# A change to a kernel

A Trainium2 kernel in raw Bass. Each change is traced through the code before it is run; then its result is given, and at the end why.

## The inputs

From the reference program:

~~~python
D_MODEL = 2048
BATCH = 1
SEQ = 256
DEPTH = 2
GRID_W = 64
CTX_LEN = 256
HEAD_DIM = 128
N_Q_HEADS = 8
N_KV_HEADS = 2
Q_PER_KV = N_Q_HEADS // N_KV_HEADS
ATTN_W = N_Q_HEADS * HEAD_DIM
KV_W = N_KV_HEADS * HEAD_DIM
Q_BLOCK = 128
ATTN_SCALE = HEAD_DIM ** -0.5
ROPE_THETA = 10000.0
AXIS_DIM = HEAD_DIM // 2
N_FREQ = AXIS_DIM // 2
CONV_CH = 1024
CONV_WIDTH = 31
CHUNK = 128
SGU_W = D_MODEL
SGU_GROUPS = 8
SGU_GW = SGU_W // SGU_GROUPS
EV_SPLITS = [KV_W, 2 * KV_W, 2 * KV_W + ATTN_W, 2 * KV_W + 2 * ATTN_W,
             2 * KV_W + 2 * ATTN_W + 2 * CONV_CH]
EV_IN = 2 * KV_W + 2 * ATTN_W + 3 * CONV_CH
EV_MIX = ATTN_W + CONV_CH
OD_IN = 3 * SGU_W
N_EVEN = (DEPTH + 1) // 2
N_ODD = DEPTH // 2
EPS = 1e-6
_first_inputs = first_inputs
_narrow_inputs = first_inputs
DEPTH_2 = 1
ATTN_HEADS = 8
ATTN_HEAD_DIM = 128
ATTN_WIDTH = ATTN_HEADS * ATTN_HEAD_DIM
SSM_WIDTH = D_MODEL // 4
SSM_GROUP = 16
SSM_GROUPS = SSM_WIDTH // SSM_GROUP
SSM_STATE = 64
DT_MIN = 1e-3
def setup_inputs(seed=0):
    out = dict(first_inputs(seed))
    for name, value in second_inputs(seed + 1).items():
        if name != "x":
            out[name + "_2"] = value
    return out
def setup_inputs(seed=0):
    import zlib
    import numpy as np
    out = dict(_drawn_inputs(seed))
    spreads = {}
    factors = {'b_ada_2': 8.0,
     'norm1_w_2': 8.0,
     'b_forget_2': 8.0,
     'q_norm_w_2': 8.0,
     'k_norm_w_2': 8.0,
     'ssm_A_re_2': 64.0,
     'ssm_A_im_2': 64.0,
     'ssm_log_dt_2': 64.0,
     'ssm_B_re_2': 64.0,
     'ssm_B_im_2': 64.0,
     'ssm_C_re_2': 64.0,
     'ssm_C_im_2': 64.0,
     'ssm_D_2': 8.0,
     'w_glu_2': 8.0,
     'b_glu_2': 8.0,
     'w_ssm_up_2': 3.148,
     'norm2_w_2': 8.0,
     'w_peer_q_2': 4.836,
     'peer_sub_keys_2': 4.858,
     'peer_u_2': 5.439,
     'peer_v_2': 4.847}
    for name, (base, spread) in spreads.items():
        noise = np.random.default_rng([zlib.crc32(name.encode()), seed]).standard_normal(out[name].shape)
        drawn = base * np.exp(spread * noise) if base else spread * noise
        out[name] = __import__('jax').numpy.asarray(drawn.astype(out[name].dtype))
    for name, factor in factors.items():
        out[name] = (out[name] * factor).astype(out[name].dtype)
    return out
~~~

## The kernel

This version passes the check below. Parts that the changes do not touch are left out, as marked.

~~~python
from contextlib import ExitStack
import concourse.bass as bass
from concourse import mybir
from concourse.alu_op_type import AluOpType as ALU
import numpy as np
F32 = mybir.dt.float32
U32 = mybir.dt.uint32
ACT = mybir.ActivationFunctionType
AX = mybir.AxisListType.X
P = 128
TOK = 256
D = 2048
DT = D // P
EPS = 1e-6
CHUNK = 2048
SLOTS = 4
HEADS = 8
HD = 128
# ... lines 19 to 35 left out
LATE_FROM = 104
FREED = 32
# ... lines 38 to 43 stand in the diff
HALF = D // 2
NEG = -1e30
# ... lines 46 to 59 left out
CHUNK0, UNIT0 = {}, {}
_c = _u = 0
for _n, _k, _g in STREAM:
    CHUNK0[_n], UNIT0[_n] = _c, _u
# ... lines 64 to 74 left out
COLUMNS_ON_PE = [1, 4, 6, 9, 12, 14]
# ... lines 76 to 90 left out
    stream, first = MIDDLE[name]
    return UNIT0[stream] + first
def middle_chunk(name):
    stream, first = MIDDLE[name]
# ... lines 95 to 173 left out
def build(nc, xT, ctxT, consts, conds, conds_by_row, vecs, weights, first, ada, keysT, wsT, bs, peer_u, v_rows, v_blocks, out):
    x_kept = nc.dram_tensor("x_kept", (P, 2 * D), F32).ap()
    with ExitStack() as ctx:
# ... lines 177 to 183 left out
        proj = sb("proj", [P, 48, TOK])
        ring = sb("ring", [P, SLOTS, CHUNK])
        ring_at = nc.sbuf_base - 4 * SLOTS * CHUNK
# ... lines 187 to 192 stand in the diff
        mods = sb("mods", [P, 14 * 16])
        gs = sb("gs", [P, 16])
        gs2 = sb("gs2", [P, 16])
        rstd = sb("rstd", [P, TOK])
        small = sb("small", [P, 192])
        powers = sb("powers", [P, 8, 2, 16])
        seeds = sb("seeds", [P, 2, 16, 16])
# ... lines 200 to 205 stand in the diff
        B7 = ctx.enter_context(nc.psum_tensor("B7", [P, 512], F32))
        O = [B6, B7]
# ... lines 208 to 210 left out
        def V(name):
            a, w = VEC[name]
            return vec[:, a:a + w]
        def mod(name):
            return mods[:, 16 * MOD[name]:16 * MOD[name] + 16]
        def flat(ap):
            return ap.rearrange("p a b -> p (a b)")
# ... lines 218 to 221 left out
        ident, ones = C("ident"), C("ones")
# ... lines 223 to 238 left out
        eps = small[:, 8:9]
        var2 = att[:, 1536:1792]
        cum, bias_left = att[0:16, 1024:1280], att[0:16, 1280:1536]
        f_min, f_exp_row = att[0:16, 1536:1792], att[0:16, 1792:2048]
        part_sums, f_parts = att[:, 1792:2048], att[:, 1024:1280]
# ... lines 244 to 252 left out
        middle_in = {"od": (h, half_sums), "gates": (h, gate_sums), "gates_late": (h, gate_sums),
                     "od_out": (proj[:, 16:32, :], sums_at(0)), "w_out": (proj[:, 0:16, :], sums_at(16))}
        late_squares = flat(proj[:, 32:48, :])
        def weight_sums(name, i):
# ... lines 257 to 262 stand in the diff
        v_tok = [flat(proj[:, 8 * tk:8 * tk + 8, :]) for tk in range(2)]
        v_sums, v_mean, v_std = small[:, 176:184], small[:, 184:186], small[:, 186:188]
# ... lines 265 to 301 left out
        w_in = [sem(f"w_in{s}") for s in range(SLOTS)]
        ada_in = [sem(f"ada_in{s}") for s in range(FIRST_SLOTS)]
        unit_done, unit_evac = sem("unit_done"), sem("unit_evac")
# ... lines 305 to 307 left out
        sum_in, sum_done, std_ready = sem("sum_in"), sem("sum_done"), sem("std_ready")
        folded, var_in = sem("folded"), sem("var_in")
        group_sums, group_sums_kept = sem("group_sums"), sem("group_sums_kept")
        h_scaled, h_ready, hc_ready = sem("h_scaled"), sem("h_ready"), sem("hc_ready")
# ... lines 312 to 328 left out
        g3_done, g3_ready = sem("g3_done"), sem("g3_ready")
# ... lines 330 to 349 left out
        def _(sp):
# ... lines 351 to 390 left out
            for i, (part, tk) in enumerate(((0, 0), (1, 0), (1, 1), (0, 1))):
                sp.wait_ge(out_ready, i + 1)
                sp.dma_start(out[tk * P:(tk + 1) * P, part * HALF:(part + 1) * HALF],
                             x_tok[:, tk * D + part * HALF:tk * D + (part + 1) * HALF]).then_inc(stored, 16)
            sp.wait_ge(stored, 64)
        @block.gpsimd
        def _(pool):
            pool.wait_ge(x_in[0], 16)
            halves = C("halves").unsqueeze(1).unsqueeze(3).to_broadcast([P, 16, 2, 16])
            def expand(dst, name):
                columns = V(name).rearrange("p (a c) -> p a c", a=16)
                return nc.gpsimd.tensor_tensor(dst.rearrange("p (a h c) -> p a h c", a=16, h=2),
                                               columns.unsqueeze(2).to_broadcast([P, 16, 2, 16]), halves, ALU.mult)
# ... lines 404 to 414 stand in the diff
                if n == ADA0 + 16 * 7 + SLOTS:
                    expand_b()
# ... lines 417 to 419 left out
                elif n >= FIRST_SLOTS:
                    t, part = (n - FIRST_SLOTS) // 2, n % 2
                    if t in COLUMNS_ON_PE:
                        pool.wait_ge(group_sums, COLUMNS_ON_PE.index(t) + 1)
# ... lines 424 to 427 left out
                if n == FIRST_SLOTS - 2:
                    pool.wait_ge(sum_done, 1)
                pool.dma_start(ada_at(n), ada[n]).then_inc(ada_in[ada_slot(n)], 16)
            pool.wait_ge(ada_used, ADA_USED0 + 16 * len(ADA))
            for n in range(2 * NSLOT):
# ... lines 433 to 435 left out
                if before is None and n >= EARLY:
                    pool.wait_ge(unit_done, NUNIT - SLOTS + 1 + RING_ROWS.index(ROW_SLOT[n]))
# ... lines 438 to 456 left out
        def _(pe):
            unit_bank = lambda u: G[u % 2]
# ... lines 459 to 469 left out
            def dense(name, rhss, k=DT, first=0, count=None, fresh=None, coming=None, bank_free=False):
                per = len(rhss)
                n = dict((a, b) for a, b, _ in STREAM)[name]
                count = n if count is None else count
                c0, u0 = CHUNK0[name] + first, UNIT0[name] + first * per
                def chunk(j, i):
                    c = c0 + j
                    pe.wait_ge(w_in[c % SLOTS], 16 * (c // SLOTS + 1) + 16 * i)
                    for e in range(per):
                        u = u0 + j * per + e
                        if u >= 2 and not bank_free:
                            pe.wait_ge(unit_evac, u - 1 + i * SLOTS * per)
                        unit(c % SLOTS, e * k * P if per * k == DT else 0, k, rhss[e], u, unit_bank(u),
                             fresh if j == 0 and e == 0 else None, coming if j == 0 and e == 0 else None)
                whole = count // SLOTS
                if whole >= 2 and u0 >= 2 and (SLOTS * per) % 2 == 0:
                    with pe.Fori(0, whole) as i:
                        for j in range(SLOTS):
                            chunk(j, i)
                    for j in range(whole * SLOTS, count):
                        chunk(j, 0)
                else:
                    for j in range(count):
                        chunk(j, 0)
            def last_unit(name, rhs, sums_within):
                c, u = CHUNK0[name] + DT - 1, UNIT0[name] + DT - 1
                pe.wait_ge(w_in[c % SLOTS], 16 * (c // SLOTS + 1))
                pe.wait_ge(unit_evac, u - 1)
                for t in range(DT):
                    if t == DT // 2:
                        sums_within()
# ... lines 501 to 518 stand in the diff
                    if t % (at_a_time or n) == 0:
                        sums[0] += 1
                        pe.wait_ge(sum_in, sums[0])
                    mm = nc.tensor.matmul(bank[:, 0:TOK], lhsT=ones, rhs=src[:, t * TOK:(t + 1) * TOK],
                                          start=(t == 0), stop=(t == n - 1))
                mm.then_inc(sum_done, 1)
            def sum_piece(t, n, added, squares):
                sums[0] += 1
                pe.wait_ge(sum_in, sums[0])
                if n == 4:
                    at = t * P if added is att else t * TOK
                    return nc.tensor.matmul(B7[:, 0:TOK], lhsT=ones, rhs=added[:, at:at + TOK], start=(t == 0), stop=False)
                for e in range(t, t + n):
# ... lines 532 to 546 stand in the diff
                    c = e % 4
                    mm = nc.tensor.matmul(B6[32 * c:32 * c + 32, 0:TOK], lhsT=gs2[:, e:e + 1].to_broadcast([P, 32]),
                                          rhs=late_squares[:, e * TOK:(e + 1) * TOK],
# ... lines 550 to 557 stand in the diff
                pe.wait_ge(head_sq, heads_n[0])
                for i in range(2):
# ... lines 560 to 696 left out
            def ez_and_mean():
                ez(6)
                pe.wait_ge(unit_evac, UNIT0["ez"] + 7)
                feature_sum(flat(proj[:, 8:16, :]), CONV_T, bank=G[1])
            def ez_after_mean():
                pe.wait_ge(sum_in, sums[0] + 1)
                ez(8)
            def zb_and_variance():
                zb(2)
                pe.wait_ge(unit_evac, UNIT0["ez"] + 9)
                feature_sum(flat(proj[:, 16:24, :]), CONV_T, bank=G[1])
            def zb_after_variance():
                pe.wait_ge(std_ready, 3)
                zb(3)
            attention(0, 4, lambda hh: proj[:, hh, :], lambda hh: kv_keys[:, hh // 4, :],
                      lambda hh, kt: vtok[:, kt * 256 + (hh // 4) * P:kt * 256 + (hh // 4 + 1) * P],
                      sq[:, 2048:3072], False,
                      {0: lambda: ez(4, 2), 1: ez_and_mean, 2: lambda: ez(7), 3: ez_after_mean, 4: zb_and_variance,
# ... lines 715 to 721 stand in the diff
                w11, _, w21, w22 = [ring[:, c % SLOTS, 512 * j:512 * (j + 1)] for j in range(4)]
                t1, t2, t3, t4 = weight_sums(name, i)
                products = ((rhs[:, k, 0:P], w11), (rhs[:, 8 + k, 0:P], w21), (s2[:, k, :], t2), (s3[:, k, :], t3),
                            (s1[:, k, :], t1), (s4[:, k, :], w22), (rhs[:, 8 + k, P:2 * P], t4))
                pe.wait_ge(w_in[c % SLOTS], 16 * (c // SLOTS + 1))
# ... lines 727 to 734 left out
                mm.then_inc(unit_done, 1)
            def middle_by_sevens(name):
                rhs, sums = middle_in[name]
                stream, first = MIDDLE[name]
                u = middle_unit(name)
                for k in range(8):
                    waits = {}
                    if k == 0:
                        waits = {2: ((halves_made, HALVES_MADE[name]),), 6: ((unit_evac, u),)}
                        if name == "gates_late":
                            waits[0] = ((unit_evac, u - 2),)
                    by_sevens(name, rhs, sums, middle_banks[name], middle_chunk(name) + k, k, k, waits)
# ... lines 747 to 749 left out
                for f in range(8):
                    for tk in range(2):
                        mm = nc.tensor.transpose(M[:, f * TOK + tk * P:f * TOK + (tk + 1) * P],
# ... lines 753 to 763 stand in the diff
                for k in range(8):
                    i = 8 * part + k
# ... lines 766 to 768 left out
                    elif k == 0:
                        waits = {6: ((unit_evac, UNIT0["wv"]),)}
                    by_sevens("wv", h, half_sums, seven_banks, CHUNK0["wv"] + i, i, k, waits)
# ... lines 772 to 800 left out
            middle_by_sevens("od_out")
            residual_sums(0)
            dense("od_out", [proj[:, 16:32, :]], first=14, count=1)
# ... lines 804 to 812 stand in the diff
                                      start=(t < 4), stop=(t >= DT - 4))
            mm.then_inc(group_sums, 1)
            def fold_forget():
                pe.wait_ge(group_sums_kept, len(COLUMNS_ON_PE) + 2)
                nc.tensor.matmul(B7[0:16, TOK:2 * TOK], lhsT=C("fold"), rhs=f_parts, start=True, stop=True).then_inc(folded, 1)
# ... lines 818 to 881 left out
            pe.wait_ge(unit_evac, UNIT0["v2"] + 8)
# ... lines 883 to 896 left out
            dense("gates", [h], first=22, count=2)
            dense("w_out", [proj[:, 0:16, :]], first=0, count=4,
# ... lines 899 to 912 stand in the diff
                if n >= 2:
                    pe.wait_ge(ht_copied, n - 1)
# ... lines 915 to 918 left out
            def key_scores(r):
                if r == 0:
                    pe.wait_ge(keys_in, 16)
                pe.wait_ge(unit_evac, UNIT0["peer_q"] + r + 1)
                if r >= 2:
                    pe.wait_ge(sc_copied, r - 1)
                for half in range(2):
# ... lines 926 to 936 stand in the diff
                if r > 2:
                    key_scores(r - 1)
# ... lines 939 to 947 left out
            def turn_coefs(tk):
                pe.wait_ge(coef_ready, tk + 1)
                nc.tensor.transpose(turned_coefs[tk], dots[:, 1, tk, :], ident).then_inc(turned, 1)
# ... lines 951 to 1044 left out
        def _(act):
            def leave(u, dst, func, i=0, per=0, scale=1.0, bias=0.0):
                act.wait_ge(unit_done, u + 1 + i)
                nc.scalar.activation(dst, G[u % 2][:, 0:TOK], func, bias=bias, scale=scale).then_inc(unit_evac, 1)
            def leave_many(u0, tile0, n, func):
                if n >= 8:
                    with act.Fori(0, n // 4) as i:
                        for j in range(4):
                            leave(u0 + j, flat(proj[:, :, :])[:, bass.ds((tile0 + j) * TOK + i * (4 * TOK), TOK)], func, i=4 * i)
                else:
                    for j in range(n):
                        leave(u0 + j, proj[:, tile0 + j, :], func)
            def leave_gated(u0, gate, tiles_=range(DT)):
                for n in tiles_:
                    leave(u0 + n, h[:, n, :], ACT.Identity, scale=gate[:, n:n + 1])
            def leave_middle(name, dst, func, gate=None):
                act.wait_ge(mid_turned, TURNED[name])
                first = MIDDLE[name][1]
                for f in range(first, first + 8):
                    nc.scalar.activation(dst[:, f, :], M[:, (f - first) * TOK:(f - first + 1) * TOK], func,
                                         scale=1.0 if gate is None else gate[:, f:f + 1]).then_inc(unit_evac, 1)
# ... lines 1066 to 1072 stand in the diff
                act.wait_ge(sum_done, sums[0])
                nc.scalar.activation(rstd[:, :], bank[:, 0:TOK], ACT.Sqrt, bias=eps, scale=1.0 / n).then_inc(std_ready, 1)
# ... lines 1075 to 1081 stand in the diff
                            act.wait_ge(shift_done, tiles_on_dve_before(t) + 1)
                    nc.scalar.activation(h[:, t, :], h[:, t, :], ACT.Identity, bias=shift[:, t:t + 1],
                                         scale=gs[:, t:t + 1]).then_inc(h_ready, 1)
                    if t in after:
                        after[t]()
# ... lines 1087 to 1092 stand in the diff
                act.wait_ge(head_sums, hn[0])
                used = slice(0, 16 * n)
                nc.scalar.activation(head_rows[used, row, :], (B6 if row else M)[used, 0:TOK], ACT.Sqrt,
                                     bias=eps[used, :], scale=1.0 / HD).then_inc(head_std, 1)
            def softmax_steps(base, nk, pt, scale, between={}):
                w = nk * P
                def exps(hh):
# ... lines 1100 to 1102 left out
                    for qt in range(2):
                        src = M[:, qt * w:(qt + 1) * w] if nk == 4 else att[:, qt * w:(qt + 1) * w]
                        nc.scalar.activation(att[:, qt * w:(qt + 1) * w], src, ACT.Exp, bias=small[:, 2 + qt:3 + qt],
                                                 scale=scale, accum_out=small[:, 4 + qt:5 + qt]).then_inc(exp_done, 1)
                exps(0)
                for hh in range(HEADS):
# ... lines 1109 to 1111 left out
                    nc.scalar.activation(pt, M[:, 1024:1024 + nk * 256], ACT.Copy).then_inc(pt_copied, 1)
# ... lines 1113 to 1149 left out
            def modulate_ctx(first):
                for t in range(first, first + 8):
                    nc.scalar.activation(hc[:, t, :], hc[:, t, :], ACT.Identity, bias=mod("shift0c")[:, t:t + 1],
                                         scale=small[:, 176 + t:177 + t]).then_inc(hc_ready, 1)
# ... lines 1154 to 1175 left out
            nc.scalar.activation(sq[:, 3072:4096], M[:, 1024:2048], ACT.Copy).then_inc(v_ready, 1)
            def ez(first, count=1):
                leave_many(UNIT0["ez"] + first, 25 + first, count, ACT.Silu)
            def conv_silu():
                act.wait_ge(conv_normed, 1)
                for t in range(CONV_T):
                    nc.scalar.activation(proj[:, 8 + t, :], proj[:, 8 + t, :], ACT.Silu, bias=V("ln_b")[:, t:t + 1],
                                         scale=V("ln_g")[:, t:t + 1]).then_inc(conv_act, 1)
# ... lines 1184 to 1192 left out
                          {0: lambda: ez(4, 2), 1: lambda: ez(6), 2: lambda: ez(7), 3: lambda: ez(8), 4: zb_and_std,
                           5: lambda: zb(3), 6: zb_and_conv, 7: lambda: zb(5, 3)})
# ... lines 1195 to 1205 stand in the diff
            leave_many(u + 12, 28, 4, ACT.Gelu_apprx_tanh)
            for part in range(2):
                for n, (tk, half) in enumerate(((0, 0), (1, 1), (0, 1), (1, 0))):
                    act.wait_ge(v_block, 4 * part + n + 1)
                    if part == 1 and n == 0:
                        act.sem_inc(unit_evac, 7)
                    elif n == 3:
                        act.sem_inc(unit_evac, 8 - 7 * part)
# ... lines 1214 to 1217 left out
            leave_many(UNIT0["oz"], 32, 2, ACT.Silu)
            act.wait_ge(v_var_in, 1)
            nc.scalar.activation(v_std, v_std, ACT.Sqrt, bias=eps, scale=1.0 / D).then_inc(v_std_out, 1)
            leave_many(UNIT0["oz"] + 2, 34, 12, ACT.Silu)
# ... lines 1222 to 1235 stand in the diff
                act.wait_ge(ssm_bt, 1)
                nc.scalar.activation(sq[:, 0:1024], M[:, 0:1024], ACT.Copy).then_inc(ssm_btc, 1)
# ... lines 1238 to 1249 left out
            def values_by_token(part, banks):
                act.wait_ge(unit_done, UNIT0["v2"] + 4 * part + 4)
                for tk in range(2):
                    at = 20 + 4 * tk + 2 * part
                    nc.scalar.activation(flat(proj[:, at:at + 2, :]), banks[tk][:, 0:512], ACT.Copy).then_inc(unit_evac, 2)
# ... lines 1255 to 1272 left out
            act.wait_ge(unit_evac, UNIT0["attn_up"])
# ... lines 1274 to 1280 left out
            act.wait_ge(unit_done, UNIT0["gates"])
            leave_many(UNIT0["gates"], 0, 2, ACT.Sigmoid)
            leave_middle("gates", proj[:, :, :], ACT.Sigmoid)
            leave_many(UNIT0["gates"] + 10, 10, 2, ACT.Sigmoid)
            leave_middle("gates_late", proj[:, :, :], ACT.Sigmoid)
# ... lines 1286 to 1291 stand in the diff
            def keep_scores(r):
                act.wait_ge(sc_done, r + 1)
                for tk in range(2):
                    ins = nc.scalar.activation(scores[tk][:, r * P:(r + 1) * P], O[r % 2][:, tk * P:(tk + 1) * P], ACT.Copy)
                ins.then_inc(sc_copied, 1)
            def to_tokens(dst, n):
                act.wait_ge(ht_done, n + 1)
                b = n % 4
# ... lines 1300 to 1308 stand in the diff
                leave(UNIT0["peer_q"] + r, proj[:, r, :], ACT.Copy)
                if r > 2:
# ... lines 1311 to 1318 left out
            def keep_picks(tk):
                act.wait_ge(turned, 2 * tk + 1)
                nc.scalar.activation(kept[:, tk * 256:(tk + 1) * 256], turned_picks[tk], ACT.Copy).then_inc(turned_kept, 1)
# ... lines 1322 to 1325 left out
            def keep_coefs(tk):
                act.wait_ge(turned, 2 * tk + 2)
                nc.scalar.activation(kept_coef[:, tk * P:(tk + 1) * P], turned_coefs[tk], ACT.Copy).then_inc(turned_kept, 1)
            def one_hots(g):
# ... lines 1330 to 1332 left out
                for s in range(2):
                    for k in range(4):
                        ins = nc.scalar.activation(both[:, s, k * P:(k + 1) * P], C("iota_keys"), ACT.Abs,
                                                   bias=kept_idx(s, 4 * g + k), scale=-1.0)
# ... lines 1337 to 1341 left out
                for k in range(4):
                    ins = nc.scalar.activation(both[:, 0, k * P:(k + 1) * P], both[:, 0, k * P:(k + 1) * P], ACT.Copy,
                                               scale=kept_coef[:, 4 * g + k:4 * g + k + 1])
# ... lines 1345 to 1387 left out
            def weigh_hot(g):
                act.wait_ge(hot_marked, g + 1)
                far = hot[1][:, g % 2, 0, :]
                for k in range(4):
                    n = P + 4 * g + k
                    ins = nc.scalar.activation(far[:, k * P:(k + 1) * P], far[:, k * P:(k + 1) * P], ACT.Copy,
                                               scale=kept_coef[:, n:n + 1])
# ... lines 1395 to 1409 left out
        def _(dve):
            V_ = nc.vector
            counts = {}
            def step(ins, on=None):
                s, key = (dve_step, "step") if on is None else (on, on.name)
                counts[key] = counts.get(key, 0) + 1
                ins.then_inc(s, 1)
                dve.wait_ge(s, counts[key])
            tt = V_.tensor_tensor
            sums = {"sum": 0, "std": 0}
# ... lines 1420 to 1451 left out
            def mods_from(g):
                dve.wait_ge(ada_used, ADA_USED0 + 16 * (g + 1))
            def norm_weight(dst, norm, scale):
                step(V_.scalar_tensor_tensor(out=dst, in0=scale, scalar=1.0, in1=norm, op0=ALU.add, op1=ALU.mult))
# ... lines 1456 to 1615 left out
            for k in range(4):
                dve.wait_ge(x_in[k], 16)
                four = flat(x[:, 4 * k:4 * k + 4, :])
                squares = sq[:, 4 * k * TOK:4 * (k + 1) * TOK]
# ... lines 1620 to 1702 left out
            dve.sem_inc(sum_in, 1)
# ... lines 1704 to 1718 left out
            dve.wait_ge(unit_evac, UNIT0["zb"] + 4)
            step(tt(conv[:, 0:6, :], conv[:, 0:6, :], proj[:, 32:38, :], ALU.mult), on=mix_ready)
            ada_part(1, 5, 4)
            dve.wait_ge(unit_evac, UNIT0["zb"] + 6)
            step(tt(conv[:, 6:8, :], conv[:, 6:8, :], proj[:, 38:40, :], ALU.mult), on=mix_ready)
            def add_residual(name, k, added=None, kept=sq):
                t, n = PIECES[k]
                dve.wait_ge(unit_evac, UNIT0[name] + t + n)
                xs, squares = flat(x[:, t:t + n, :]), kept[:, t * TOK:(t + n) * TOK]
                step(tt(xs, xs, flat(h[:, t:t + n, :]), ALU.add))
                step(tt(squares, xs, xs, ALU.mult), on=None if n == 4 else sum_in)
                if n == 4:
                    add_tiles(squares if added is None else added[:, 512 * k:512 * k + 512], squares, 4)
# ... lines 1732 to 1741 stand in the diff
                step(tt(s1, h21, h22, ALU.add), on=halves_made)
                step(tt(s2, s1, h11, ALU.subtract), on=halves_made)
                step(tt(s3, h11, h21, ALU.subtract), on=halves_made)
                step(tt(s4, h12, s2, ALU.subtract), on=halves_made)
            def sum_weights(name, i):
# ... lines 1747 to 1749 left out
                dve.wait_ge(w_in[c % SLOTS], 16 * (c // SLOTS + 1))
                if i >= 2:
                    dve.wait_ge(unit_done, u - 1)
# ... lines 1753 to 1756 left out
            def join_middle(name):
# ... lines 1758 to 1773 left out
                dve.wait_ge(unit_done, middle_unit(name) + 8)
                step(tt(c21, c21, p4, ALU.add), on=halves_made)
            ada_part(1, 9, 6)
            add_residual("ev_out", 0)
            ada_part(1, 15, 1)
# ... lines 1779 to 1791 stand in the diff
            for i in range(8):
                sum_weights("od", i)
# ... lines 1794 to 1797 left out
            def leave_sevens(part):
# ... lines 1799 to 1818 left out
                dve.wait_ge(unit_done, UNIT0["wv"] + 8 * part + 8)
# ... lines 1820 to 1897 left out
            dve.wait_ge(sum_done, 6)
            step(V_.tensor_scalar(var2, B7[:, 0:TOK], EPS / D, EPS * EPS, ALU.mult, ALU.add))
            dve.wait_ge(folded, len(COLUMNS_ON_PE) + 1)
            step(V_.scalar_tensor_tensor(out=var2, in0=B6[:, TOK:2 * TOK], scalar=1.0 / D, in1=var2, op0=ALU.mult, op1=ALU.add), on=var_in)
            sums["std"] += 1
# ... lines 1903 to 1908 stand in the diff
                times(tmp4, c, d)
                step(tt(dst, dst, tmp4, op), on=on)
            dve.wait_ge(folded, len(COLUMNS_ON_PE) + 2)
# ... lines 1912 to 1981 left out
            for i in range(8):
                sum_weights("gates_late", i)
                if i == 2:
                    dve.wait_ge(unit_evac, gates + 10)
# ... lines 1986 to 1993 left out
            dve.wait_ge(unit_evac, gates + 12)
            step(tt(part(8, 4), part(8, 4), part(28, 4), ALU.mult))
            dve.wait_ge(unit_evac, gates + 20)
# ... lines 1997 to 2001 left out
            dve.wait_ge(unit_evac, gates + 24)
# ... lines 2003 to 2007 left out
            for i in range(8):
# ... lines 2009 to 2011 left out
                elif i == 3:
                    add_residual("w_out", 0, kept=late_squares)
                elif i > 1:
# ... lines 2015 to 2032 stand in the diff
            tvp = [tile(36), rstd[:, :]]
# ... lines 2034 to 2208 left out
    first = early.reshape(DT, P, FIRST * P)
# ... lines 2210 to 2223 left out
        if any(w is m for m in (u_, od_out_, w_out_)):
# ... lines 2225 to 2277 left out
~~~

## The check

Each version is built for the chip and then run in the instruction-level simulator with its race detector on. The run must end, and the outputs must be finite and agree with the reference within bounds. A version can fail by a data race, a semaphore race, a deadlock, NaN or inf, wrong values, a read of memory that it has not written, or a refusal by the build. The simulator fills memory that was never written with NaN and refuses most reads of bytes that still belong to an earlier tile.

## Change 1, to the kernel above

~~~diff
--- before.py
+++ after.py
@@ -38,6 +38,8 @@
 V_ON_PE = [4 + 5 * i for i in range(8)]
 EARLY_DENSE = {8: 0, 12: 1, 16: 2, 20: 3, 24: 4, 28: 5, 25: 6, 29: 7}
 PAIRS = P // 2
+BESIDE = 260
+BORDER = {"od": 1, "w_in": 2, "peer_q": 3}
 BSLOTS = 3
 FIRST_OUT = NSLOT + 48
 DENSE_OUT = 2 * NSLOT - 8
@@ -187,6 +189,7 @@
         aring = sb("aring", [P, SLOTS, CHUNK])
         acc = sb("acc", [P, 2, CHUNK])
         sq = sb("sq", [P, DT * TOK])
+        sq_at = nc.sbuf_base - 4 * DT * TOK
         att = sb("att", [P, CONV_T * PADW])
         cst = sb("cst", [P, NCONST])
         vec = sb("vec", [P, D])
@@ -200,6 +203,7 @@
         dots = sb("dots", [P, 2, 2, P])
         head_rows = dots[:, :, :, :].rearrange("p a b c -> p a (b c)")
         mix = [nc.alloc_sbuf_tensor_at(f"mix{k}", [P, P // FREED, P, FREED], F32, offset=at) for k, at in enumerate((x_at, ring_at))]
+        across = nc.alloc_sbuf_tensor_at("across", [P, DT, BESIDE], F32, offset=sq_at)
         M = ctx.enter_context(nc.psum_tensor("M", [P, 2048], F32))
         G = [ctx.enter_context(nc.psum_tensor(f"G{i}", [P, 512], F32)) for i in range(2)]
         B6 = ctx.enter_context(nc.psum_tensor("B6", [P, 512], F32))
@@ -257,6 +261,11 @@
             if name in ("gates", "gates_late"):
                 return gate_weight_sums[i % 2]
             return [sq[:, (i % 2) * D + 512 * k:(i % 2) * D + 512 * (k + 1)] for k in range(4)]
+        unnormed = {"od": flat(proj[:, :, :])[:, 48 * TOK - DT * BESIDE:].rearrange("p (t c) -> p t c", t=DT),
+                    "w_in": across, "peer_q": across}
+        unnormed_bank = {"od": [M[:, 0:512], M[:, 512:1024]], "w_in": [M[:, 0:512], M[:, 512:1024]], "peer_q": G}
+        shift_products = small[:, 188:190]
+        pieces_in = {}
         spare_bank = G[1 - UNIT0["oz"] % 2]
         seven_banks = [M[:, 512 * i:512 * (i + 1)] for i in range(4)] + [B6[:, :], B7[:, :], spare_bank[:, :]]
         middle_banks = {name: seven_banks[0:6] + [G[1 - middle_unit(name) % 2][:, :]] for name in MIDDLE}
@@ -404,11 +413,11 @@
             def expand_b():
                 pool.wait_ge(consts_in, 32)
                 pool.wait_ge(tables_ready, 1)
-                pool.wait_ge(sum_done, 6)
+                pool.wait_ge(unit_done, UNIT0["w_in"] + 2)
                 expand(att[:, 0:512], "B_re")
                 expand(att[:, 512:1024], "B_im").then_inc(ssm_bc, 1)
             def expand_c():
-                pool.wait_ge(h_scaled, 10)
+                pool.wait_ge(h_scaled, 14)
                 expand(sq[:, 1024:1536], "C_re")
                 expand(sq[:, 1536:2048], "C_im").then_inc(ssm_c, 1)
             for n in range(ADA0 + 16 * len(ADA)):
@@ -501,18 +510,29 @@
                     mm = nc.tensor.matmul(unit_bank(u)[:, 0:TOK], lhsT=ring[:, c % SLOTS, t * P:(t + 1) * P],
                                           rhs=rhs[:, t, :], start=(t == 0), stop=(t == DT - 1))
                 mm.then_inc(unit_done, 1)
-            def two_fresh_units(name, fresh):
-                c0, u0 = CHUNK0[name], UNIT0[name]
+            def two_units_unnormed(name, within):
+                c0, u0, xs, banks = CHUNK0[name], UNIT0[name], unnormed[name], unnormed_bank[name]
                 for j in range(2):
                     pe.wait_ge(w_in[(c0 + j) % SLOTS], 16 * ((c0 + j) // SLOTS + 1))
-                    pe.wait_ge(unit_evac, u0 + j - 1)
-                for t in range(DT):
-                    pe.wait_ge(h_ready, 16 * fresh + t + 1)
+                for i in range(DT + 2):
+                    if i in within:
+                        within[i]()
                     for j in range(2):
-                        mm = nc.tensor.matmul(unit_bank(u0 + j)[:, 0:TOK], lhsT=ring[:, (c0 + j) % SLOTS, t * P:(t + 1) * P],
-                                              rhs=h[:, t, :], start=(t == 0), stop=(t == DT - 1))
-                        if t == DT - 1:
-                            mm.then_inc(unit_done, 1)
+                        t = i - 2 * j
+                        if t == 0:
+                            pe.wait_ge(unit_evac, u0 + j - 1)
+                        if 0 <= t < DT:
+                            if j == 0:
+                                pe.wait_ge(h_ready, 32 * BORDER[name] - 16 + t + 1)
+                            mm = nc.tensor.matmul(banks[j if name != "peer_q" else (u0 + j) % 2][:, 0:TOK + 1],
+                                                  lhsT=ring[:, (c0 + j) % SLOTS, t * P:(t + 1) * P],
+                                                  rhs=xs[:, t, 0:TOK + 1], start=(t == 0), stop=(t == DT - 1))
+                            if t == DT - 1:
+                                mm.then_inc(unit_done, 1)
+            def units_normed(name):
+                pe.wait_ge(unit_evac, UNIT0[name])
+                dense(name, [h], first=2, count=2, fresh=2 * BORDER[name], bank_free=True)
+                pe.wait_ge(unit_evac, UNIT0[name] + 2)
             sums = [0]
             def feature_sum(src, n, at_a_time=None, bank=B7):
                 for t in range(n):
@@ -532,15 +552,17 @@
                     mm = nc.tensor.matmul(B7[:, 0:TOK], lhsT=ones, rhs=squares[:, e * TOK:(e + 1) * TOK], start=False,
                                           stop=(e == DT - 1))
                 return mm
-            def residual_sum(squares, *pieces):
+            def residual_sum(name, squares, *pieces):
                 for k in pieces:
                     t, n = PIECES[k]
                     mm = sum_piece(t, n, squares, squares)
+                    pieces_in[name, k] = sums[0]
                     if k == len(PIECES) - 1:
                         mm.then_inc(sum_done, 1)
             def residual_sums(k):
                 t, n = PIECES[k]
                 mm = sum_piece(t, n, att, late_squares)
+                pieces_in["od_out", k] = sums[0]
                 if k == len(PIECES) - 1:
                     mm.then_inc(sum_done, 1)
                 for e in range(t, t + n):
@@ -550,8 +572,9 @@
                                           start=(e < 4), stop=(e >= DT - 4))
                 if k == len(PIECES) - 1:
                     mm.then_inc(group_sums, 1)
-                    pe.wait_ge(group_sums_kept, len(COLUMNS_ON_PE) + 1)
-                    nc.tensor.matmul(B6[:, TOK:2 * TOK], lhsT=ones, rhs=part_sums, start=True, stop=True).then_inc(folded, 1)
+            def fold_sums():
+                pe.wait_ge(group_sums_kept, len(COLUMNS_ON_PE) + 1)
+                nc.tensor.matmul(B6[:, TOK:2 * TOK], lhsT=ones, rhs=part_sums, start=True, stop=True).then_inc(folded, 1)
             heads_n = [0, 0]
             def head_sum(n, squares=head_sq_at, row=0):
                 heads_n[0] += 1
@@ -715,7 +738,7 @@
                        5: zb_after_variance, 6: lambda: zb(4), 7: lambda: zb(5, 3)})
             dense("ev_out", [proj], first=0, count=4, coming=[(mix_ready, 1, range(0, 14)), (mix_ready, 2, range(14, 16))])
             dense("ev_out", [proj], first=4, count=10)
-            residual_sum(sq, 0, 1)
+            residual_sum("ev_out", sq, 0, 1)
             dense("ev_out", [proj], first=14, count=1)
             def by_sevens(name, rhs, sums, banks, c, i, k, n_waits):
                 s1, s2, s3, s4 = sums
@@ -753,11 +776,10 @@
                                                  out[2 * tk + f // 4][:, f % 4 * P:(f % 4 + 1) * P], ident)
                 mm.then_inc(mid_turned, 1)
                 dense(stream, [rhs], first=first + 9, count=1, bank_free=True)
-            residual_sum(sq, 2)
-            last_unit("ev_out", proj, lambda: residual_sum(sq, 3))
-            residual_sum(sq, 4)
-            two_fresh_units("od", 1)
-            dense("od", [h], first=2, count=2)
+            residual_sum("ev_out", sq, 2)
+            last_unit("ev_out", proj, lambda: residual_sum("ev_out", sq, 3))
+            two_units_unnormed("od", {3: lambda: residual_sum("ev_out", sq, 4)})
+            units_normed("od")
             middle_by_sevens("od")
             dense("od", [h], first=14, count=2)
             def values_by_sevens(part):
@@ -804,9 +826,9 @@
             residual_sums(1)
             residual_sums(2)
             last_unit("od_out", proj[:, 16:32, :], lambda: residual_sums(3))
-            residual_sums(4)
-            two_fresh_units("w_in", 2)
-            dense("w_in", [h], first=2, count=2)
+            two_units_unnormed("w_in", {3: lambda: residual_sums(4), 6: fold_sums})
+            units_normed("w_in")
+            pe.wait_ge(std_ready, 6)
             for t in range(DT):
                 c, at = t % 4, VEC["w_f"][0] + 16 * t
                 mm = nc.tensor.matmul(B7[32 * c:32 * c + 32, 0:TOK], lhsT=vec[:, at:at + 32], rhs=h[:, t, :],
@@ -899,14 +921,16 @@
                   coming=[(merged, 1, [0, 1, 2, 3, 4, 5, 6, 7, 12, 13, 14, 15]), (merged, 2, range(8, 12))])
             middle_by_sevens("w_out")
             dense("w_out", [proj[:, 0:16, :]], first=14, count=1)
-            residual_sum(late_squares, 0, 1, 2)
-            last_unit("w_out", proj[:, 0:16, :], lambda: residual_sum(late_squares, 3))
-            residual_sum(late_squares, 4)
+            residual_sum("w_out", late_squares, 0, 1, 2)
+            last_unit("w_out", proj[:, 0:16, :], lambda: residual_sum("w_out", late_squares, 3))
+            two_units_unnormed("peer_q", {3: lambda: residual_sum("w_out", late_squares, 4)})
+            def spread_gate(first):
+                for t in range(first, first + 8):
+                    mm = nc.tensor.matmul(M[:, t * P:(t + 1) * P], lhsT=mod("gate3")[:, t:t + 1].to_broadcast([P, P]),
+                                          rhs=ident, start=True, stop=True)
+                return mm
             pe.wait_ge(ada_used, ADA_USED0 + 16 * len(ADA))
-            for t in range(DT):
-                mm = nc.tensor.matmul(M[:, t * P:(t + 1) * P], lhsT=mod("gate3")[:, t:t + 1].to_broadcast([P, P]), rhs=ident,
-                                      start=True, stop=True)
-            mm.then_inc(g3_done, 1)
+            spread_gate(0)
             def turn_to_tokens(src, n):
                 b = n % 4
                 half = (b % 2) * 1024
@@ -926,11 +950,12 @@
                     mm = nc.tensor.matmul(O[r % 2][:, half * P:(half + 1) * P], lhsT=proj[:, r, half * P:(half + 1) * P],
                                           rhs=keys[:, r * P:(r + 1) * P], start=True, stop=True)
                 mm.then_inc(sc_done, 1)
-            two_fresh_units("peer_q", 3)
+            key_scores(0)
+            key_scores(1)
+            spread_gate(8).then_inc(g3_done, 1)
+            pe.wait_ge(h_ready, 32 * BORDER["peer_q"] + DT)
             pe.wait_ge(g3_ready, 1)
             turn_to_tokens(h, 0)
-            key_scores(0)
-            key_scores(1)
             turn_to_tokens(h, 1)
             for r in range(2, 16):
                 dense("peer_q", [h], first=r, count=1)
@@ -1066,7 +1091,7 @@
             def leave_gated_middle(name, gate):
                 leave_gated(UNIT0[name], gate, range(4))
                 leave_middle(name, h, ACT.Identity, gate)
-                leave_gated(UNIT0[name], gate, range(12, DT))
+                leave_gated(UNIT0[name], gate, [12])
             sums = [0]
             def std(n, count=1, bank=B7):
                 sums[0] += count
@@ -1075,7 +1100,7 @@
             def modulate(nth, shift, after={}):
                 for t in range(DT):
                     if nth:
-                        act.wait_ge(h_scaled, 5 * (nth - 1) + (t > 0) + t // 4 + 1)
+                        act.wait_ge(h_scaled, 7 * (nth - 1) + (t > 0) + t // 4 + 1)
                     else:
                         act.wait_ge(first_scaled, t + 1)
                         if t not in COLUMNS_ON_PE:
@@ -1087,6 +1112,28 @@
                     if not nth and t + 1 in COLUMNS_ON_PE:
                         act.wait_ge(group_sums, COLUMNS_ON_PE.index(t + 1) + 1)
                         nc.scalar.activation(column_sums, B7[:, 0:TOK], ACT.Copy).then_inc(group_sums_kept, 1)
+            def scale_unnormed(name, behind, k, shift, tiles_):
+                act.wait_ge(sum_in, pieces_in[behind, k])
+                nc.scalar.activation(unnormed[name][:, tiles_[0]:tiles_[-1] + 1, TOK], shift[:, tiles_[0]:tiles_[-1] + 1], ACT.Copy)
+                for t in tiles_:
+                    nc.scalar.activation(unnormed[name][:, t, 0:TOK], x[:, t, :], ACT.Copy,
+                                         scale=gs[:, t:t + 1]).then_inc(h_ready, 1)
+                if 14 in tiles_:
+                    nc.scalar.activation(small[:, 10:11], eps, ACT.Sqrt)
+            def leave_unnormed(name, tile0, func):
+                for j in range(2):
+                    act.wait_ge(h_scaled, 7 * (BORDER[name] - 1) + 5 + j + 1)
+                    nc.scalar.activation(proj[:, tile0 + j, :], proj[:, tile0 + j, :], func,
+                                         bias=shift_products[:, j:j + 1]).then_inc(unit_evac, 1)
+            def leave_last(name, behind, gate, shift):
+                u = UNIT0[behind]
+                scale_unnormed(name, behind, 2, shift, range(0, 4))
+                leave_gated(u, gate, [13])
+                scale_unnormed(name, behind, 2, shift, range(4, 12))
+                leave_gated(u, gate, [14])
+                scale_unnormed(name, behind, 3, shift, range(12, 15))
+                leave_gated(u, gate, [15])
+                scale_unnormed(name, behind, 4, shift, [15])
             hn = [0]
             def head_stds(n, row=0):
                 hn[0] += 1
@@ -1195,11 +1242,13 @@
             act.dma_start(att[:, 0:1024], wsT).then_inc(spatial_in, 16)
             act.dma_start(att[:, 1024:2048], bs.partition_broadcast(P)).then_inc(spatial_in, 16)
             act.wait_ge(ada_used, ADA_USED0 + 16)
-            leave_gated(UNIT0["ev_out"], mod("gate0"))
+            leave_gated(UNIT0["ev_out"], mod("gate0"), range(13))
+            leave_last("od", "ev_out", mod("gate0"), mod("shift1"))
             std(D)
             modulate(1, mod("shift1"))
             u = UNIT0["od"]
-            leave_many(u, 16, 4, ACT.Gelu_apprx_tanh)
+            leave_unnormed("od", 16, ACT.Gelu_apprx_tanh)
+            leave_many(u + 2, 18, 2, ACT.Gelu_apprx_tanh)
             act.wait_ge(trig_in, 1)
             nc.scalar.activation(small[:, 64:96], small[:, 64:96], ACT.Sin).then_inc(trig_out, 1)
             leave_middle("od", proj[:, 16:32, :], ACT.Gelu_apprx_tanh)
@@ -1222,14 +1271,16 @@
             leave_many(UNIT0["oz"] + 14, 46, 2, ACT.Silu)
             act.wait_ge(ada_used, ADA_USED0 + 64)
             leave_gated_middle("od_out", mod("gate1"))
+            leave_last("w_in", "od_out", mod("gate1"), mod("shift2"))
             act.wait_ge(group_sums, len(COLUMNS_ON_PE) + 1)
             nc.scalar.activation(part_sums, B6[:, 0:TOK], ACT.Copy, scale=1.0 / 32).then_inc(group_sums_kept, 1)
             act.wait_ge(var_in, 1)
             nc.scalar.activation(var2, var2, ACT.Sqrt).then_inc(std_ready, 1)
             modulate(2, mod("shift2"))
+            leave_unnormed("w_in", 0, ACT.Identity)
             std(D)
             u = UNIT0["w_in"]
-            leave_many(u, 0, 4, ACT.Copy)
+            leave_many(u + 2, 2, 2, ACT.Copy)
             act.wait_ge(group_sums, len(COLUMNS_ON_PE) + 2)
             nc.scalar.activation(f_parts, B7[:, 0:TOK], ACT.Copy).then_inc(group_sums_kept, 1)
             def copy_b():
@@ -1286,6 +1337,7 @@
             leave_many(UNIT0["gates"] + 20, 24, 4, ACT.Sigmoid)
             act.wait_ge(ada_used, ADA_USED0 + 112)
             leave_gated_middle("w_out", mod("gate2"))
+            leave_last("peer_q", "w_out", mod("gate2"), mod("shift3"))
             act.dma_start(keys, keysT).then_inc(keys_in, 16)
             std(D)
             modulate(3, mod("shift3"))
@@ -1300,9 +1352,11 @@
                 half = (b % 2) * 1024
                 nc.scalar.activation(dst[:, (b // 2) * D + half:(b // 2) * D + half + 1024], M[:, half:half + 1024],
                                      ACT.Copy).then_inc(ht_copied, 1)
-            leave_many(UNIT0["peer_q"], 0, 2, ACT.Copy)
+            leave_unnormed("peer_q", 0, ACT.Identity)
             keep_scores(0)
             keep_scores(1)
+            act.wait_ge(g3_done, 1)
+            nc.scalar.activation(att[:, 0:D], M[:, :], ACT.Copy).then_inc(g3_ready, 1)
             to_tokens(sq, 0)
             to_tokens(sq, 1)
             for r in range(2, 16):
@@ -1732,10 +1786,16 @@
             def scaled_into_h(by):
                 for t, n in ((0, 1), (1, 3), (4, 4), (8, 4), (12, 4)):
                     step(tt(h[:, t:t + n, :], x[:, t:t + n, :], over_tiles(by, n), ALU.mult), on=h_scaled)
-            def normed_into_h(norm, scale):
-                norm_weight(gs[:, :], norm, scale)
+            def scale_units(name, tile0, by):
+                for j in range(2):
+                    dve.wait_ge(unit_done, UNIT0[name] + j + 1)
+                    bank = unnormed_bank[name][j if name != "peer_q" else (UNIT0[name] + j) % 2]
+                    step(V_.tensor_copy(shift_products[:, j:j + 1], bank[:, TOK:TOK + 1]))
+                    step(tt(proj[:, tile0 + j, :], bank[:, 0:TOK], by, ALU.mult), on=h_scaled)
+            def normed_into_h(name, tile0):
                 root()
                 scaled_into_h(rstd[:, :])
+                scale_units(name, tile0, rstd[:, :])
             def sum_halves(src, sums):
                 h11, h12, h21, h22 = src[:, 0:8, 0:P], src[:, 8:16, 0:P], src[:, 0:8, P:2 * P], src[:, 8:16, P:2 * P]
                 s1, s2, s3, s4 = sums
@@ -1779,13 +1839,14 @@
             ada_part(2, 0, 7)
             add_residual("ev_out", 1)
             ada_part(2, 7, 9)
+            mods_from(1)
+            mods_from(2)
+            norm_weight(gs[:, :], V("norm_g1"), mod("scale1"))
             add_residual("ev_out", 2)
             add_residual("ev_out", 3)
             add_residual("ev_out", 4)
-            mods_from(1)
-            mods_from(2)
-            normed_into_h(V("norm_g1"), mod("scale1"))
-            dve.wait_ge(h_ready, 2 * DT)
+            normed_into_h("od", 16)
+            dve.wait_ge(h_ready, 3 * DT)
             sum_halves(h, half_sums)
             state_tables()
             ada_part(3, 0, 2)
@@ -1903,6 +1964,7 @@
             dve.wait_ge(std_ready, sums["std"])
             step(V_.reciprocal(var2, var2))
             scaled_into_h(var2)
+            scale_units("w_in", 0, var2)
             root()
             def cross(dst, a, b, c, d, op, on=None):
                 times(dst, a, b)
@@ -2015,18 +2077,17 @@
                     ada_tiles(1)
             join_middle("w_out")
             ada_tiles(4)
+            mods_from(7)
+            mods_from(8)
+            norm_weight(gs[:, :], V("norm2_w"), mod("scale3"))
             add_residual("w_out", 1, kept=late_squares)
             add_residual("w_out", 2, kept=late_squares)
             ada_tiles(1)
             add_residual("w_out", 3, kept=late_squares)
             for left in late_tiles:
                 ada_part(*left, 1)
-            mods_from(7)
-            mods_from(8)
             add_residual("w_out", 4, kept=late_squares)
-            normed_into_h(V("norm2_w"), mod("scale3"))
-            dve.wait_ge(g3_done, 1)
-            step(V_.tensor_copy(att[:, 0:D], M[:, :]), on=g3_ready)
+            normed_into_h("peer_q", 0)
             tile = lambda n: flat(proj[:, n:n + 1, :])
             sv = [tile(32 + k).rearrange("p (r k) -> p r k", r=16) for k in range(2)]
             si = [tile(34 + k).bitcast(U32) for k in range(2)]
~~~

### Trace

1. Hunks in order.
- Constants `BESIDE`, `BORDER`.
- `sq_at`, and `across` over `sq`.
- `unnormed`, `unnormed_bank`, `shift_products` = `small[:, 188:190]`, `pieces_in`.
- Pool: `expand_b` waits on `unit_done`, `expand_c` on `h_scaled` 14.
- PE: `two_units_unnormed` (M or G, 257 columns), `units_normed`, named `residual_sum`, `fold_sums` split off; the od, w_in and peer_q borders; `spread_gate` halves; key scores moved earlier.
- ACT: `leave_gated_middle` stops at 12; `modulate` counts by 7; `scale_unnormed`, `leave_unnormed`, `leave_last`; the gate copy into `att`.
- DVE: `scale_units`, early `norm_weight`, `h_ready` 3*DT, gate copy removed.

2. Does `across` stay inside owned bytes? It has 16*260 = 4160 floats, `sq` has 4096. Tile 15 covers 3900 to 4156, so its end lies in `att[:, 0:61]`, allocated next. The range is backed. Columns 257 to 259 are never read; 0:256 and column 256 are written by ACT. The od view starts at 12288-4160 = 8128, tile 31.75 of `proj`, and ends at 12288. `sq_at` is taken directly after `sq`, in bounds.

3. Does the spill into `att` race at w_in? PE reads `att[:, 0:256]` in `residual_sums(0)`. ACT writes tile 15 after `leave_gated(u, gate, [15])`, which waits for `unit_done` of the last od_out unit. The Trainium skill's TensorE page says matmuls complete in program order, so that read has ended. `expand_b` overwrites `att[:, 0:1024]` after `unit_done` UNIT0["w_in"]+2, when PE has read the last of `across`, and the residual sums as well. `expand_c` waits 14, which includes both w_in `scale_units` steps, after both units. Both waits cover the new reader.

4. `h_ready` counts. First norm 16. od: 16 unnormed tiles to 32, `modulate(1)` to 48. PE waits 32*1-16+t+1 = 17..32; DVE waits 3*DT = 48. w_in: 49..64, then 65..80. peer_q: 81..96, then 97..112; PE waits 96+16 = 112. `fresh=2*BORDER` gives 2 and 4 for od and w_in; with the old form 16*fresh+t+1 these start at 33 and 65. `unit` itself is left out, but the old `two_fresh_units` used that form.

5. `h_scaled` counts. Each border makes 5+2 = 7. `modulate`: t=0 needs 1, t=1 needs 2, t=4 needs 3, t=12 needs 5. `leave_unnormed` needs 6 and 7, then 13 and 14, then 20 and 21. Every target matches its step.

6. Does ACT see finished `x`, `gs` and shift? `pieces_in` is filled while the PE body is traced, before the ACT body. Piece 2's `sum_in` follows its `step` additions, and ACT then reads tiles 0..11. At ev_out, `norm_weight` and `mods_from` precede piece 2; at w_out they precede piece 1. For w_in the weight code is left out; PE uses `gs2` from piece 0 onward, but the `gs` and shift writes cannot be shown. Piece 3 covers 12..14 by the shape of `leave_last`; DVE needs `unit_evac` through tile 14, and ACT leaves 14 before waiting on it.

7. Can the early mods waits stall DVE on itself? For ev_out, `ada_part(2, 0, 7)` and `ada_part(2, 7, 9)` complete group 2 and `(1, 15, 1)` closes group 1. For w_out, `mods_from(8)` waits for 16*9 = 144 past the base, ahead of one `ada_tiles(1)` and the `late_tiles` loop. If those leftovers belonged to group 8, DVE would block. Ten groups are suggested by gate2 at 112, then 7 and 8, then gate3; so up to 16 leftovers belong to gate3. The list is left out; the stall is possible, not shown.

8. Cycle at w_in: PE reaches i=3 with `h_ready` 51 and waits for piece 4's `sum_in`. DVE needs unit 15's evacuation, ACT gives it without needing the new units. At i=6 PE waits for `group_sums_kept`; ACT copies B6 once `group_sums` arrives from i=3, after its `leave_last`. The folded sum lets DVE reach `var_in`, ACT takes the root, DVE scales, then waits for the two units, which PE finishes alone. `root()` comes after `scale_units`, and ACT's `std(D)` after `leave_unnormed`, so these agree too. Pool's longer wait needs only these units; `gate1` and shift2 loads precede it by group.

9. od and w_in accumulate in M banks 0 and 1; residual sums use B7 and B6, so the open groups of these units never share a bank with those of the sums. DVE reads M bank 0 while PE finishes bank 1. `units_normed` waits for `unit_evac` UNIT0, freeing both G banks despite `bank_free=True`, then UNIT0+2 before M is reused. peer_q in G waits u0-1 and u0, exactly the previous user of each bank. B7's forget matmul waits `std_ready` 6: conv is 3, od 4, `var2` 5, `std(D)` 6. That is the new guard for ACT's B7 read.

10. Evacuation totals. ev_out: 13+3. od_out and w_out: 4+8+1+3 = 16. `leave_unnormed` adds two and `leave_many(u + 2, ...)` the next two.

11. peer_q: `key_scores(0)` and `(1)` need `unit_evac` +1, +2 from `leave_unnormed`, which follows `std(D)`, so B7 is free. M had been evacuated by `unit_evac` u0. ACT keeps both scores, waits `g3_done`, copies M to `att[:, 0:D]`; PE reuses M only after `g3_ready`. `across`'s tail in `att` was read before `g3_done`. DVE's later reads of `att` are left out, though it must wait on later ACT increments for its scores. `keys` is placed in lines left out.

12. Operands and values. `tt` reads one PSUM input and one SBUF; ACT bias is `[P, 1]` SBUF. Result is `by * W(gs x) + W shift`, which equals the normed product. `proj` 16, 17 or 0, 1 are written after `unit_done` of the new units, past every PE read of the previous rhs. `small[:, 188:190]` starts past `v_std`; the ctx scales there are used early. `small[:, 10:11]` has no other printed user. The shift-column copy has no increment, but the Trainium skill's PSUM page calls ScalarE strict FIFO and the next tile's activation increments.

13. Weighing: no printed line gives a fault. The forecast is a pass. The riskiest access is `across` tile 15 in `att[:, 0:61]`, closed by `leave_gated(u, gate, [15])` before it and the `unit_done` wait in `expand_b` after it. Residual risk is the `mods_from(8)` stall and unseen aliases of `small[:, 10:11]`.

Verdict before the run: it passes the check (chance of passing: 77 in 100).

### Result

The version passed the check.

## Why change 1 passed

A near version failed with a data race:

~~~text
PsumBankConflict: PSUM bank conflict (core 0): PE WRITE(B7) and the earlier Activation READ(B7) both use PSUM bank 7, partitions 0-31, and nothing orders them: the earlier instruction is Activation instruction #292 and engine PE is only synchronized with Activation instructions through #291.
Prior Instruction I-10993 : ACT Activation wait:S[sum_done]>=6 out=[dt.float32@rstd_set:[[256, 128], [1, 256]]] in=[dt.float32@B7_set:[[512, 128], [1, 256]], dt.float32@small_set+8:[[192, 128], [1, 1]], 0.00048828125, 0] func=ActivationFunctionType.Sqrt  update:S[std_ready]++1
[cut]
~~~

From that version to this one:

~~~diff
--- before.py
+++ after.py
@@ -829,4 +829,5 @@
             two_units_unnormed("w_in", {3: lambda: residual_sums(4), 6: fold_sums})
             units_normed("w_in")
+            pe.wait_ge(std_ready, 6)
             for t in range(DT):
                 c, at = t % 4, VEC["w_f"][0] + 16 * t
~~~

The tightest place is bank B7 at the w_in border. On ACT, `leave_unnormed("w_in", 0, ACT.Identity)` now stands before `std(D)`, whose Sqrt reads B7. On PE, `units_normed` ends with `pe.wait_ge(unit_evac, UNIT0[name] + 2)`, and both of those increments come from `leave_unnormed`, so they prove nothing about the Sqrt. The next PE work writes B7 for the forget sums.

`pe.wait_ge(std_ready, 6)` closes this. Conv's last std is 3, od's is 4, the Sqrt of `var2` is 5, and the B7 Sqrt is 6.

The near version lacks only that line. Its message names the PE write and ACT instruction #292, I-10993, the Sqrt that waits `sum_done` 6 and reads B7. PE was synchronized through #291, likely the second activation of `leave_unnormed`. In the kernel before the change, `std(D)` preceded `leave_many(u, 0, 4, ACT.Copy)`. The following `dense` units waited on those evacuations, so the read was covered.

The rule is in the message and on the Trainium skill's PSUM page: two engines may not touch one bank and quadrant unordered. The page says such a collision raises an error and mostly corrupts the reads. A chip run of either version: not run.

The trace in hindsight. The forecast was right. Step 9 decided it: it counts `std_ready` to 6 and calls the wait "the new guard for ACT's B7 read", which the near run confirms. Step 13 ranks `across` tile 15 as the riskiest access and leaves B7 out, although the near version failed there. Recounts agree: `h_scaled` targets 6 and 7, 13 and 14, 20 and 21; `h_ready` up to 112; the w_in wait of 51 before i=3. Steps 6, 7, 11 and 12 rest partly on left-out lines, and step 7's ten groups are a guess. For the simulator, the pass settles the doubts over `mods_from(8)`, the w_in weights and `small[:, 10:11]`.

To carry over. When evacuations move ahead of another read on the same engine, check whether the consumer's wait on those evacuations was also what ordered that read of a PSUM bank. If it was, count the semaphore that the read itself increments and find a wait for that value before the bank's next write.
